# A change to a kernel

A Trainium2 kernel in Tile. Each change is traced through the code before it is run; then its result is given, and at the end why.

## The inputs

From the reference program:

~~~python
D_MODEL = 1024
BATCH = 1
SEQ = 256
DEPTH = 2
CTX_LEN = 256
GRID_W = 64
N_MIXERS = 4
Q_BLOCK = 128
ROPE_THETA = 10000.0
NORM_EPS = 1e-6
N_MOD = 9
D_FF = 2816
NEG_INF = -1e30
DA_QK_DIM = 64
DA_HEADS = D_MODEL // (2 * DA_QK_DIM)
DA_V_DIM = 2 * DA_QK_DIM
DA_QKV = 2 * DA_HEADS * 2 * DA_QK_DIM + DA_HEADS * DA_V_DIM
GA_HEAD_DIM = 128
GA_HEADS = D_MODEL // GA_HEAD_DIM
GA_KV_HEADS = 2
MLA_HEADS = 16
MLA_Q_RANK = 256
MLA_KV_RANK = 128
MLA_NOPE_DIM = 64
MLA_ROPE_DIM = 32
MLA_V_DIM = 64
SWA_HEAD_DIM = 64
SWA_HEADS = D_MODEL // SWA_HEAD_DIM
SWA_KV_HEADS = 2
WINDOW = 128
BAND = Q_BLOCK + 2 * WINDOW
ROPE_THETA_2 = 500000.0
ROPE_DIM = 16
DSA_HEADS = 8
DSA_HEAD_DIM = 64
DSA_NOPE_DIM = DSA_HEAD_DIM - ROPE_DIM
DSA_KV_RANK = 128
DSA_V_DIM = 64
IDX_HEADS = 4
IDX_DIM = 64
INDEX_TOPK = 256
SB_HEADS = 8
SB_HEAD_DIM = 64
ML_HEADS = 4
ML_HEAD_DIM = 128
ML_CHUNK = 64
ML_CONV = 4
N_BRANCHES = 3
BRANCH_WIDTH = 512
DSA_Q_WIDTH = DSA_HEADS * DSA_HEAD_DIM
def setup_inputs(seed=0):
    out = dict(first_inputs(seed))
    for name, value in second_inputs(seed + 1).items():
        if name != "x":
            out[name + "_2"] = value
    return out
def setup_inputs(seed=0):
    import zlib
    import numpy as np
    out = dict(_drawn_inputs(seed))
    spreads = {}
    factors = {'da_subln': 4.095,
     'ga_q_norm': 8.0,
     'ga_k_norm': 8.0,
     'dsa_kv_norm_w_2': 8.0,
     'ml_i_bias_2': 182.065,
     'ml_f_bias_2': 3.047,
     'ml_norm_w_2': 8.0,
     'norm_w_2': 4.714,
     'final_norm_w_2': 22.691}
    for name, (base, spread) in spreads.items():
        noise = np.random.default_rng([zlib.crc32(name.encode()), seed]).standard_normal(out[name].shape)
        drawn = base * np.exp(spread * noise) if base else spread * noise
        out[name] = __import__('jax').numpy.asarray(drawn.astype(out[name].dtype))
    for name, factor in factors.items():
        out[name] = (out[name] * factor).astype(out[name].dtype)
    return out
~~~

## The kernel

This version passes the check below. Parts that the changes do not touch are left out, as marked.

~~~python
import numpy as np
import concourse.bass as bass
from concourse import mybir
F32 = mybir.dt.float32
F32R = mybir.dt.float32r
AF = mybir.ActivationFunctionType
ALU = mybir.AluOpType
AX = mybir.AxisListType
PSUM = bass.MemoryType.PSUM
D = 1024
KC = 8
DFF = 2816
EPS = 1e-6
LAMBDA_INIT = 0.8 - 0.6
PSUM_TAGS = ({"p": 2, "s": 2, "a": 2, "o": 1, "f": 1}, {"p": 2, "s": 2, "a": 1, "b": 3})
PSUM_OF = {}
for _t, _n in (("p", "psq psk psv pstok psvec pscond"), ("s", "psS psst pslam"), ("ps", "psg psy psG"), ("o", "pso psR"),
               ("f", "psada"), ("of", "psQ psO"), ("a", "psrot psvt pspt psot psadt psqs")):
    PSUM_OF.update({(0, n): _t for n in _n.split()})
for _t, _n in (("p", "psp psckv"), ("s", "psL psI psR psst psol"), ("a", "psrot psvec psiw psct psuk psqa psdt psya psf"),
               ("b", "pstk psz psC psyb pscm psmS psn psyc psgt")):
    PSUM_OF.update({(1, n): _t for n in _n.split()})
SBUF_TAGS = ({"y": 9, "t": 3, "P": 4},
             {"d": 10, "e": 7, "m": 7, "t": 1, "th": 2, "E": 3, "br": 4, "mg": 3, "z": 2, "mix": 4})
SBUF_OF = {}
for _t, _n in (("y", "y q kk v"), ("t", "sg g adasb vT trot osq o ksq qsq lr lp vr crow csil"), ("P", "P0 P1 PT P adaw"),
               ("d", "kz iq kR sc csq ck dq qa olat dPT ya"), ("e", "sbq sbk sbv sbvt yb"), ("m", "mlu mlth mlv wt hn yc"),
               ("th", "th tho uk ukT"), ("E", "rl dE"), ("br", "bh bl"), ("mg", "mg"), ("z", "z"), ("mix", "acc")):
    SBUF_OF.update({n: _t for n in _n.split()})
PASSES = ((0, 6), (6, 14), (14, 22))
HALF = (slice(0, 256), slice(256, 512))
def rows_of(ap, p=128):
    return ap.rearrange("(k p) c -> p k c", p=p)
class Block:
    def __init__(self, tc, I, out, probe=None):
        self.tc, self.nc, self.I, self.out, self.probe = tc, tc.nc, I, out, probe
        self.turns, self.feeds = {}, []
    def load(self, src, nk, cols):
        raw = self.rawp.tile([128, 8, 256], F32, name="raw", tag="raw")
        self.nc.sync.dma_start(raw[:, 0:nk, 0:cols], src.rearrange("(k p) c -> p k c", p=128))
        return raw
    def unit(self, raw, nk, c0, cols=128):
        nc = self.nc
        wh = self.wp.tile([128, 8, cols], F32R, name="wh", tag=f"wh{cols}")
        wl = self.wp.tile([128, 8, cols], F32R, name="wl", tag=f"wl{cols}")
        r = raw[:, 0:nk, c0:c0 + cols]
        nc.scalar.copy(wh[:, 0:nk, :], r)
        nc.vector.tensor_sub(wl[:, 0:nk, :], r, wh[:, 0:nk, :].bitcast(F32))
        return wh, wl
    def mm3(self, ps, w, k, xh, xl, first, last):
        mm = self.nc.tensor.matmul
        wh, wl = w
        mm(ps, lhsT=wh[:, k, :], rhs=xh, start=first, stop=False)
        mm(ps, lhsT=wh[:, k, :], rhs=xl, start=False, stop=False)
        mm(ps, lhsT=wl[:, k, :], rhs=xh, start=False, stop=last)
    def split(self, hi, lo, src):
        self.nc.scalar.copy(hi, src)
        self.nc.vector.tensor_sub(lo, src, hi.bitcast(F32))
    def setup(self):
        nc, I, cp = self.nc, self.I, self.cp
        self.ident = cp.tile([128, 128], F32, name="ident")
        nc.sync.dma_start(self.ident, I['k_ident'])
        self.ones = cp.tile([128, 128], F32, name="ones")
        nc.vector.memset(self.ones, 1.0)
        self.perm2 = cp.tile([128, 128], F32, name="perm2")
        self.neghalf = cp.tile([128, 16], F32, name="neghalf")
        nc.vector.memset(self.neghalf, -0.5)
        crow = self.t2("crow")[0:16, 0:128]
        nc.scalar.dma_start(crow[0:8, :], I['c'].rearrange("o (k p) -> (o k) p", p=128))
        nc.scalar.dma_start(crow[8:16, :], I['c_ctx'].rearrange("(k p) -> k p", p=128))
        csil = self.t2("csil")[0:16, 0:128]
        nc.scalar.activation(csil, crow, AF.Silu)
        ps = self.pst("pscond")
        nc.tensor.transpose(ps[:, 0:16], csil, self.ident[0:16, 0:16])
        self.cst = cp.tile([128, 8, 32], F32, name="cst")
        nc.vector.memset(self.cst, 0.0)
        nc.vector.tensor_copy(self.cst[:, :, 0:2], ps[:, 0:16].rearrange("p (c k) -> p k c", c=2))
        self.adab = self.vecs([I['ada_b'][i].rearrange("(r p) -> r p", p=128) for i in range(2)], "adab")
        self.ng = self.vecs([I['norm_g'].rearrange("i j (r p) -> (i j r) p", p=128)], "ng")
        self.mT = [cp.tile([128, 72, 2], F32, name=f"mT{i}") for i in range(2)]
    def more_vecs(self, ws, name):
        v = self.vecs([a for _, a in ws], name)
        o = 0
        for n, a in ws:
            self.col[n] = v[:, o:o + a.shape[0]]
            o += a.shape[0]
    def vecs(self, aps, name):
        nc = self.nc
        n = sum(a.shape[0] for a in aps)
        dst = (self.small if self.phase else self.cp).tile([128, n], F32, name=name)
        o = 0
        todo = list(aps)
        while todo:
            rows = self.t2("vr")
            r = 0
            while todo and r + todo[0].shape[0] <= 128:
                a = todo.pop(0)
                nc.scalar.dma_start(rows[r:r + a.shape[0], 0:128], a)
                r += a.shape[0]
# ... lines 100 to 102 left out
            o += r
        return dst
    def adaln(self, i, grp, whole=False):
        nc = self.nc
        cols = min(2048, 9 * D - grp * 2048)
        nj = cols // 512
        st = {}
        def load(k):
            src = self.I['ada_w'][i, k * 128:(k + 1) * 128, grp * 2048:grp * 2048 + cols]
            if whole:
                rv = self.rawp.tile([128, 8, 256], F32, name="raw", tag="raw").rearrange("p a b -> p (a b)")
                nc.sync.dma_start(rv[:, 0:cols], src)
                st[k] = [rv[:, 512 * j:512 * (j + 1)] for j in range(nj)]
            else:
                st[k] = [self.t2("adaw") for j in range(nj)]
                for j in range(nj):
                    nc.sync.dma_start(st[k][j], src[:, 512 * j:512 * (j + 1)])
        def step(k):
            if k == 0:
                st['ps'] = self.pst("psada")
            for j in range(nj):
                nc.tensor.matmul(st['ps'][32 * j:32 * j + 32, :], lhsT=self.cst[:, k, :], rhs=st[k][j],
                                 start=k == 0, stop=k == 7, tile_position=(0, 32 * j))
        def finish():
            np_ = 32 * nj
            sb = self.t2("adasb")
            nc.vector.tensor_copy(sb[0:np_, :], st['ps'][0:np_, :])
            pt = self.pst("psadt")
            for q in range(4):
                nc.tensor.transpose(pt[:, q * 128:q * 128 + np_], sb[0:np_, q * 128:(q + 1) * 128], self.ident[0:np_, 0:np_])
            for q in range(4):
                src = pt[:, q * 128:q * 128 + np_].rearrange("p (j r) -> p j r", r=32)[:, :, 0:2]
                c0 = grp * 16 + q
                dst = self.mT[i][:, c0:c0 + 4 * nj - 3:4, :]
                b = self.adab[:, 72 * i + c0:72 * i + c0 + 4 * nj - 3:4].unsqueeze(2).to_broadcast([128, nj, 2])
                nc.vector.tensor_tensor(dst, src, b, ALU.add)
        return ([lambda: load(0)] + [lambda k=k: (step(k), load(k + 1)) for k in range(7)] + [lambda: (step(7), finish())])
    def gtab(self, i, kind, k):
        nc = self.nc
        t = self.gp.tile([128, 8, 2], F32, name="gt", tag="gt")
        if kind == 'pre':
            j, gi, add, mul = k + 1, {0: 0, 3: 2, 6: 4}[k], 1.0, 1.0
        else:
            j, gi, add, mul = k + 2, {0: 1, 3: 3, 6: 5}[k], 0.0, (1.0 if k == 3 else 0.5)
        g = self.ng[:, (i * 6 + gi) * 8:(i * 6 + gi) * 8 + 8].unsqueeze(2).to_broadcast([128, 8, 2])
        nc.vector.tensor_scalar(t, self.mT[i][:, j * 8:j * 8 + 8, :], add, mul, ALU.add, ALU.mult)
        nc.vector.tensor_tensor(t, t, g, ALU.mult)
        return t
    def rstd_rows(self, acc, n=256, mean=1.0 / D):
        nc = self.nc
        nt = n // 128
        ps = self.pst("psst")
        for t in range(nt):
            nc.tensor.matmul(ps[:, t:t + 1], lhsT=acc[:, t * 128:(t + 1) * 128], rhs=self.ones[:, 0:1])
        var = self.tp.tile([128, 4], F32, name="var", tag="var", bufs=4)
        nc.vector.tensor_scalar(var[:, 0:nt], ps[:, 0:nt], mean, EPS, ALU.mult, ALU.add)
        rs = self.tp.tile([128, 4], F32, name="rs", tag="rs", bufs=4)
        nc.gpsimd.tensor_tensor(rs[:, 0:nt], var[:, 0:nt], self.neghalf[:, 0:nt], ALU.pow)
        R = self.pst("psR")
        for t in range(nt):
            dg = self.tp.tile([128, 128], F32, name="dg", tag="dg", bufs=4)
            nc.vector.tensor_scalar(dg, self.ident, rs[:, t:t + 1], None, ALU.mult)
            nc.tensor.matmul(R[:, t * 128:(t + 1) * 128], lhsT=self.ones, rhs=dg)
        return R
    def sumsq(self, src_of, hf, tag):
        nc = self.nc
        acc = self.tp.tile([128, 256], F32, name="acc", tag=tag, bufs=2)
        for c in range(KC):
            if c == 0:
                nc.scalar.activation(acc, src_of(c), AF.Square)
            else:
                sq = self.tp.tile([128, 256], F32, name="sq", tag="sq", bufs=2)
                nc.scalar.activation(sq, src_of(c), AF.Square)
                nc.vector.tensor_add(acc, acc, sq)
        return acc
    def post_norm(self, hf, G):
        nc = self.nc
        s = HALF[hf]
        acc = self.sumsq(lambda c: self.y[c][:, s], hf, "acc")
        R = self.rstd_rows(acc)
        for c in range(KC):
            t = self.tp.tile([128, 256], F32, name="t", tag="t", bufs=4)
            nc.vector.scalar_tensor_tensor(t, self.y[c][:, s], G[:, c, hf:hf + 1], R[:, 0:256], ALU.mult, ALU.mult)
            (nc.vector if c % 2 else nc.gpsimd).tensor_tensor(self.h[hf][c], self.h[hf][c], t, ALU.add)
    def pre_norm(self, hf, G, mT, k):
        nc = self.nc
        s = HALF[hf]
        acc = self.sumsq(lambda c: self.h[hf][c], hf, "acc")
        R = self.rstd_rows(acc)
        for c in range(KC):
            t = self.tp.tile([128, 256], F32, name="t", tag="t", bufs=4)
            g = G[:, c, hf:hf + 1] if mT is not None else G[:, c:c + 1]
            nc.vector.scalar_tensor_tensor(t, self.h[hf][c], g, R[:, 0:256], ALU.mult, ALU.mult)
            if mT is None:
                nc.scalar.copy(self.xh[c][:, s], t)
                nc.vector.tensor_sub(self.xl[c][:, s], t, self.xh[c][:, s].bitcast(F32))
            else:
                B = mT[:, k * 8 + c, hf:hf + 1]
                nc.scalar.activation(self.xh[c][:, s], t, AF.Identity, bias=B)
                nc.vector.scalar_tensor_tensor(self.xl[c][:, s], t, B, self.xh[c][:, s].bitcast(F32), ALU.add, ALU.subtract)
    def new_x(self, n=512):
        self.xh = [self.xp.tile([128, n], F32R, name=f"xh{c}", tag=f"xh{c}") for c in range(KC)]
        self.xl = [self.xp.tile([128, n], F32R, name=f"xl{c}", tag=f"xl{c}") for c in range(KC)]
    def new_y(self):
        self.y = [self.t2("y") for c in range(KC)]
    def ffn(self, i, f, halves, done, fill=()):
        nc, I = self.nc, self.I
        w_in, w_out = I['ffn_w_in'][i, f], I['ffn_w_out'][i, f]
        n = 256 * len(halves)
        self.new_y()
        self.fill = list(fill)
        self.places = DFF // 128 + 4 * len(PASSES) - 2
        for pi, (p0, p1) in enumerate(PASSES):
            nk = p1 - p0
            gh, gl = {}, {}
            for c in range(p0, p1, 2):
                rg = self.load(w_in[:, c * 128:c * 128 + 256], 8, 256)
                ru = self.load(w_in[:, DFF + c * 128:DFF + c * 128 + 256], 8, 256)
                tiles = []
                order = []
                for j in range(2):
                    for raw in (rg, ru):
                        w = self.unit(raw, 8, j * 128)
                        ps = self.pst("psg")
                        tiles.append((w, ps))
                if c == 0:
                    for hf in halves:
                        s = HALF[hf]
                        for k in range(KC):
                            for w, ps in tiles:
                                self.mm3(ps[:, s], w, k, self.xh[k][:, s], self.xl[k][:, s], k == 0, k == 7)
                for j in range(2):
                    if c > 0:
                        for w, ps in tiles[2 * j:2 * j + 2]:
                            for k in range(KC):
                                self.mm3(ps[:, 0:n], w, k, self.xh[k][:, 0:n], self.xl[k][:, 0:n], k == 0, k == 7)
                    pg, pu = tiles[2 * j][1], tiles[2 * j + 1][1]
                    sg = self.t2("sg")
                    nc.scalar.activation(sg[:, 0:n], pg[:, 0:n], AF.Silu)
                    g = self.t2("g")
                    nc.vector.tensor_mul(g[:, 0:n], sg[:, 0:n], pu[:, 0:n])
                    a = self.sp.tile([128, 512], F32R, name="gh", tag="slot")
                    b = self.sp.tile([128, 512], F32R, name="gl", tag="slot")
                    nc.vector.tensor_copy(a[:, 0:n], g[:, 0:n])
                    nc.vector.tensor_sub(b[:, 0:n], g[:, 0:n], a[:, 0:n].bitcast(F32))
                    gh[c + j], gl[c + j] = a, b
                    self.place()
            last = pi == len(PASSES) - 1
            self.wout(w_out[p0 * 128:p1 * 128], [gh[k] for k in range(p0, p1)], [gl[k] for k in range(p0, p1)], halves,
                      pi == 0, done if last else None)
    def place(self):
        n = -(-len(self.fill) // max(self.places, 1))
        self.places -= 1
        for _ in range(n):
            self.fill.pop(0)()
    def wout(self, w, oh, ol, halves, first, done=None):
        nc, nk = self.nc, len(oh)
        n = 256 * len(halves)
        split = done is not None and len(halves) == 2
        for cp, cols in ((0, 2), (2, 2), (4, 4)) if split else ((0, 2), (2, 2), (4, 2), (6, 2)):
            us = []
            for c in range(cp, cp + cols, 2):
                raw = self.load(w[:, c * 128:c * 128 + 256], nk, 256)
                us += [self.unit(raw, nk, j * 128) for j in range(2)]
            for s in ([HALF[h] for h in halves] if cols == 4 else [slice(0, n)]):
                for j in range(cols):
                    ps = self.pst("psy")[:, 0:s.stop - s.start]
                    y = self.y[cp + j][:, s]
                    for k in range(nk):
                        self.mm3(ps, us[j], k, oh[k][:, s], ol[k][:, s], k == 0, k == nk - 1)
                    if first:
                        nc.scalar.copy(y, ps)
                    else:
                        nc.vector.tensor_add(y, y, ps)
                if cols == 4:
                    done(s.start // 256)
            if cols == 2:
                self.place()
        if done and not split:
            done(0)
    def proj(self, ps, w, xs, sls, nk=8):
        for s in sls:
            for k in range(nk):
                self.mm3(ps[:, s], w, k, xs[0][k][:, s], xs[1][k][:, s], k == 0, k == nk - 1)
    def t2(self, name, dt=F32):
        tag = SBUF_OF[name]
        return self.yp.tile([128, 512], dt, name=name, tag=tag, bufs=SBUF_TAGS[self.phase][tag])
    def pst(self, name):
        key = (self.phase, name)
        n = self.turns[key] = self.turns.get(key, -1) + 1
        tag = PSUM_OF[key][n % len(PSUM_OF[key])]
        return self.psA.tile([128, 512], F32, name=name, tag=tag, bufs=PSUM_TAGS[self.phase][tag])
    def tiny(self, name, n=8):
        return self.tp.tile([128, 16], F32, name=name, tag="tiny", bufs=32)[:, 0:n]
    def rope(self, x, n, perm, cs):
        nc = self.nc
        ps = self.pst("psrot")
        nc.tensor.matmul(ps[:, 0:n * 256], lhsT=perm, rhs=x)
        v = lambda a: a.rearrange("p (n t) -> p n t", t=256)
        cos = cs[:, 0:1, :].to_broadcast([128, n, 256])
        sin = cs[:, 1:2, :].to_broadcast([128, n, 256])
        tr = self.t2("trot")
        nc.vector.tensor_tensor(v(tr[:, 0:n * 256]), v(ps[:, 0:n * 256]), sin, ALU.mult)
        nc.gpsimd.tensor_tensor(v(x), v(x), cos, ALU.mult)
        nc.vector.tensor_add(x, x, tr[:, 0:n * 256])
    def load_cs(self, name):
        t = self.cp.tile([128, 2, 256], F32, name="cs", tag="cs")
        self.nc.sync.dma_start(t, self.I[name])
        return t
    def rsqrt(self, ss, n, mean, name):
        nc = self.nc
        var = self.tiny("var" + name, n)
        nc.vector.tensor_scalar(var, ss, mean, EPS, ALU.mult, ALU.add)
        rs = self.tiny("rs" + name, n)
        nc.gpsimd.tensor_tensor(rs, var, self.neghalf[:, 0:n], ALU.pow)
        return rs
    def da(self, done):
        nc, I = self.nc, self.I
        w = I['da_w_in'][0]
        self.perm2 = self.cp.tile([128, 128], F32, name="perm2")
        nc.scalar.dma_start(self.perm2, I["k_perm2"])
        self.col = {}
        self.more_vecs((('da_subln', I['da_subln']), ('ga_q_norm', I['ga_q_norm']), ('ga_k_norm', I['ga_k_norm'])), "misc1")
        cs = self.load_cs('k_cs_da')
        lr = self.t2("lr")[0:1, 0:256]
        nc.sync.dma_start(lr, I['da_lambda'].rearrange("o a b -> o (a b)"))
        l4 = lr.rearrange("o (a b) -> o a b", b=64)
        lp = self.t2("lp")[0:1, 0:128].rearrange("o (a b) -> o a b", b=64)
        nc.vector.tensor_mul(lp, l4[:, 0:4:2, :], l4[:, 1:4:2, :])
        ls = self.cp.tile([1, 4], F32, name="ls")
        nc.vector.tensor_reduce(ls[:, 0:2], lp, AX.X, ALU.add)
        nc.scalar.activation(ls[:, 0:2], ls[:, 0:2], AF.Exp)
        nc.vector.tensor_sub(ls[:, 2:3], ls[:, 1:2], ls[:, 0:1])
        nc.vector.tensor_scalar(ls[:, 2:3], ls[:, 2:3], -LAMBDA_INIT, None, ALU.add)
        pl = self.pst("pslam")
        nc.tensor.matmul(pl[:, 0:1], lhsT=self.ones[0:1, :], rhs=ls[:, 2:3])
        lam = self.cp.tile([128, 2], F32, name="lam")
        nc.vector.memset(lam[:, 0:1], 1.0)
        nc.vector.tensor_copy(lam[:, 1:2], pl[:, 0:1])
        sub = self.cp.tile([128, 1], F32, name="sub")
        nc.vector.tensor_scalar(sub, self.col['da_subln'], 1.0 - LAMBDA_INIT, None, ALU.mult)
        us = {}
        def front(h):
            if h % 2 == 0:
                raws = [self.load(w[:, g * 1024 + h * 128:g * 1024 + h * 128 + 256], 8, 256) for g in range(3)]
                for j in range(2):
                    us[h + j] = [self.unit(raw, 8, j * 128) for raw in raws]
            pqkv = [self.pst(n) for n in ("psq", "psk", "psv")]
            for s in (HALF if h == 0 else (slice(0, 512),)):
                for ps, u in zip(pqkv, us[h]):
                    self.proj(ps, u, (self.xh, self.xl), [s])
            q, kk = self.t2("q"), self.t2("kk")
            nc.scalar.mul(q, pqkv[0], 0.125)
            nc.scalar.copy(kk, pqkv[1])
            v = self.vtok(pqkv[2], self.t2("v"))
            self.rope(q[:, 0:256], 1, self.perm2, cs)
            self.rope(kk[:, 0:256], 1, self.perm2, cs)
            return q, kk, v
        oh, ol = [], []
        nxt = front(0)
        for h in range(8):
            cur = nxt
            if h < 7:
                nxt = front(h + 1)
            a, b = self.da_head(cur, lam, sub)
            oh.append(a)
            ol.append(b)
        self.new_y()
        self.wout(I['da_w_out'][0], oh, ol, (0, 1), True, done)
    def vtok(self, psv, v):
        nc = self.nc
        vT = self.t2("vT")
        nc.scalar.copy(vT, psv)
        pt = self.pst("psvt")
        for t in range(4):
            nc.tensor.transpose(pt[:, t * 128:(t + 1) * 128], vT[:, t * 128:(t + 1) * 128], self.ident)
        nc.vector.tensor_copy(v, pt)
        return v
    def da_head(self, qkv, lam, sub):
        nc = self.nc
        q, kk, v = qkv
        po = self.pst("pso")
        for qt in range(4):
            nk = 512 if qt < 2 else 256
            k0 = 512 - nk
            S = [self.pst("psS") for c in range(2)]
            nm = self.tiny("nm", 2)
            for c in range(2):
                r = slice(64 * c, 64 * c + 64)
                nc.tensor.matmul(S[c][:, 0:nk], lhsT=q[r, qt * 128:qt * 128 + 128], rhs=kk[r, k0:512])
            for c in range(2):
                nc.vector.tensor_reduce(nm[:, c:c + 1], S[c][:, 0:nk], AX.X, ALU.max, negate=True)
            sm = self.tiny("sm", 2)
            P = [self.t2("P0"), self.t2("P1")]
            for c in range(2):
                nc.scalar.activation(P[c][:, 0:nk], S[c][:, 0:nk], AF.Exp, bias=nm[:, c:c + 1], accum_out=sm[:, c:c + 1])
            rr = self.tiny("rr", 2)
            nc.vector.reciprocal(rr, sm)
            nc.vector.tensor_mul(rr, rr, lam)
            nc.vector.tensor_scalar(P[0][:, 0:nk], P[0][:, 0:nk], rr[:, 0:1], None, ALU.mult)
            nc.vector.scalar_tensor_tensor(P[0][:, 0:nk], P[1][:, 0:nk], rr[:, 1:2], P[0][:, 0:nk], ALU.mult, ALU.add)
            pt = self.pst("pspt")
            for kt in range(nk // 128):
                nc.tensor.transpose(pt[:, kt * 128:(kt + 1) * 128], P[0][:, kt * 128:(kt + 1) * 128], self.ident)
            PT = self.t2("PT")
            nc.scalar.copy(PT[:, 0:nk], pt[:, 0:nk])
            for kt in range(nk // 128):
                vk = k0 + kt * 128
                nc.tensor.matmul(po[:, qt * 128:qt * 128 + 128], lhsT=PT[:, kt * 128:(kt + 1) * 128],
                                 rhs=v[:, vk:vk + 128], start=kt == 0, stop=kt == nk // 128 - 1)
        o = self.t2("o")
        sq = self.t2("osq")
        ss = self.tiny("ss", 4)
        v4 = lambda a: a.rearrange("p (t d) -> p t d", d=128)
        nc.scalar.activation(sq, po, AF.Square)
        nc.vector.tensor_reduce(ss, v4(sq), AX.X, ALU.add)
        rs = self.rsqrt(ss, 4, 1.0 / 128, "o")
        nc.vector.tensor_tensor(v4(o), v4(po), rs.unsqueeze(2).to_broadcast([128, 4, 128]), ALU.mult)
        pt = self.pst("psot")
        for t in range(4):
            nc.tensor.transpose(pt[:, t * 128:(t + 1) * 128], o[:, t * 128:(t + 1) * 128], self.ident)
        a = self.sp.tile([128, 512], F32R, name="oh", tag="slot")
        b = self.sp.tile([128, 512], F32R, name="ol", tag="slot")
        nc.scalar.activation(a, pt, AF.Identity, scale=sub)
        nc.vector.scalar_tensor_tensor(b, pt, sub, a.bitcast(F32), ALU.mult, ALU.subtract)
        return a, b
    def ga(self, done):
        nc, I = self.nc, self.I
        w = I['ga_w_in'][0]
        cs = self.load_cs('k_cs_ga')
        gq, gk = self.col['ga_q_norm'], self.col['ga_k_norm']
        rk = self.load(w[:, 1024:1280], 8, 256)
        rv = self.load(w[:, 1280:1536], 8, 256)
        us = [[self.unit(raw, 8, j * 128) for raw in (rk, rv)] for j in range(2)]
        kvps = [[self.pst("psk"), self.pst("psv")] for j in range(2)]
        for hf in range(2):
            for j in range(2):
                for ps, u in zip(kvps[j], us[j]):
                    self.proj(ps, u, (self.xh, self.xl), [HALF[hf]])
        kv = []
        for j in range(2):
            psk, psv = kvps[j]
            k = self.sp.tile([128, 512], F32, name="gk", tag="slot")
            sq = self.t2("ksq")
            nc.scalar.activation(sq, psk, AF.Square)
            R = self.rstd_rows(sq, 512, 1.0 / 128)
            nc.scalar.activation(k, psk, AF.Identity, scale=gk)
            nc.vector.tensor_tensor(k, k, R[:, 0:512], ALU.mult)
            self.rope(k[:, 0:256], 1, self.perm2, cs)
            v = self.vtok(psv, self.sp.tile([128, 512], F32, name="gv", tag="slot"))
            kv.append((k, v))
        us = {}
        def front(h):
            if h % 2 == 0:
                raw = self.load(w[:, h * 128:h * 128 + 256], 8, 256)
                for j in range(2):
                    us[h + j] = self.unit(raw, 8, j * 128)
            psq = self.pst("psq")
            self.proj(psq, us[h], (self.xh, self.xl), [HALF[0]])
            q = self.t2("q")[:, 0:256]
            nc.scalar.activation(q, psq[:, 0:256], AF.Identity, scale=gq)
            sq = self.t2("qsq")
            nc.scalar.activation(sq[:, 0:256], psq[:, 0:256], AF.Square)
            pss = self.pst("psqs")
            for t in range(2):
                nc.tensor.matmul(pss[:, t:t + 1], lhsT=sq[:, t * 128:(t + 1) * 128], rhs=self.ones[:, 0:1])
            rq = self.rsqrt(pss[:, 0:2], 2, 1.0 / 128, "q")
            nc.vector.tensor_scalar(rq, rq, 128.0 ** -0.5, None, ALU.mult)
            self.rope(q, 1, self.perm2, cs)
            return q, rq
        def back(q, rq, k, v):
            nm, sm, rr = self.tiny("nm", 2), self.tiny("sm", 2), self.tiny("rr", 2)
            Ps = []
            S = [self.pst("psS") for t in range(2)]
            for t in range(2):
                nc.tensor.matmul(S[t], lhsT=q[:, t * 128:(t + 1) * 128], rhs=k)
                nc.vector.tensor_reduce(nm[:, t:t + 1], S[t], AX.X, ALU.max, negate=True)
            nc.vector.tensor_mul(nm, nm, rq)
            for t in range(2):
                P = self.t2("P")
                nc.scalar.activation(P, S[t], AF.Exp, bias=nm[:, t:t + 1], scale=rq[:, t:t + 1],
                                     accum_out=sm[:, t:t + 1])
                Ps.append(P)
            nc.vector.reciprocal(rr, sm)
            for t in range(2):
                nc.vector.tensor_scalar(Ps[t], Ps[t], rr[:, t:t + 1], None, ALU.mult)
            po = self.pst("pso")
            for kp in range(2):
                pt = self.pst("pspt")
                for kt in range(2):
                    for t in range(2):
                        nc.tensor.transpose(pt[:, kt * 256 + t * 128:kt * 256 + t * 128 + 128],
                                            Ps[t][:, (2 * kp + kt) * 128:(2 * kp + kt) * 128 + 128], self.ident)
                PT = self.t2("PT")
                nc.scalar.copy(PT, pt)
                for kt in range(2):
                    kk = 2 * kp + kt
                    nc.tensor.matmul(po[:, 0:256], lhsT=v[:, kk * 128:(kk + 1) * 128], rhs=PT[:, kt * 256:(kt + 1) * 256],
                                     start=kk == 0, stop=kk == 3)
            ab = self.sp.tile([128, 512], F32R, name="ohl", tag="slot")
# ... lines 503 to 506 left out
        nxt = front(0)
# ... lines 508 to 515 left out
        self.wout(I['ga_w_out'][0], oh, ol, (0,), True, done)
    def pair(self, raw, nk=8, x=None, c0=0):
        xh, xl = x or (self.xh, self.xl)
        ps = self.pst("psp")
        us = [self.unit(raw, nk, c0 + j * 128) for j in range(2)]
        for j in range(2):
            for k in range(nk):
                self.mm3(ps[:, j * 256:(j + 1) * 256], us[j], k, xh[k], xl[k], k == 0, k == nk - 1)
        return ps
    def silu_gate(self, ps, name):
        nc = self.nc
        th = self.t2("th")
        nc.scalar.activation(th, ps, AF.Tanh, scale=0.5)
        z = self.t2(name)
        nc.vector.scalar_tensor_tensor(z, th, 1.0, ps, ALU.add, ALU.mult)
        return z
    def branch_split(self, src):
        a, b = self.t2("bh", F32R), self.t2("bl", F32R)
        self.nc.vector.tensor_copy(a, src)
        self.nc.vector.tensor_sub(b, src, a.bitcast(F32))
        return a, b
    def hybrid(self, l):
# ... lines 538 to 545 left out
        rc = self.big.tile([128, 8, 76], F32, name="rc", tag="rc")
        nc.sync.dma_start(rc[:, :, 0:68], rows_of(w_in[:, 912:980]))
        nc.sync.dma_start(rc[:, :, 68:76], rows_of(w_in[:, 5076:5084]))
        rm = [self.big.tile([128, 8, 128], F32, name="rm", tag=t) for t in ("sbz", "sbe")]
# ... lines 550 to 554 left out
        ps = self.pst("psp")
# ... lines 556 to 562 left out
        ps = self.pair(self.load(w_in[:, 656:912], 8, 256))
        nc.scalar.copy(iq, ps)
        cs = self.cs2
# ... lines 566 to 570 left out
        iw = self.small.tile([128, 2, 4], F32, name="iw")
# ... lines 572 to 577 left out
        ig = self.small.tile([4, 256], F32, name="ig")
        fg = self.small.tile([4, 256], F32, name="fg")
# ... lines 580 to 588 left out
        R = self.rstd_rows(sq[:, 0:256], 256, 1.0 / 128)
# ... lines 590 to 607 left out
        uv = self.big.tile([128, 8, 64], F32, name="uv", tag="uv")
# ... lines 609 to 615 left out
        for cp in range(2):
# ... lines 617 to 628 left out
            for t in range(2):
                nk = 128 * (t + 1)
                L = [self.pst("psL")[:, 0:2 * nk].rearrange("p (h k) -> p h k", k=nk) for e in range(2)]
# ... lines 632 to 638 left out
                E = []
# ... lines 640 to 650 left out
                for st in range(t + 1):
# ... lines 652 to 654 left out
                    PT = self.t2("dPT")
# ... lines 656 to 700 left out
        for dp in range(4):
            for i in range(2):
                a = self.xp.tile([128, 256], F32R, name=f"xh{2 * dp + i}", tag=f"xh{2 * dp + i}")
                b = self.xp.tile([128, 256], F32R, name=f"xl{2 * dp + i}", tag=f"xl{2 * dp + i}")
# ... lines 705 to 716 left out
        nk = 128 * (t + 1)
        ps = [self.pst("psI").rearrange("p (h k) -> p h k", h=2) for e in range(2)]
# ... lines 719 to 737 left out
    def tok_rows(self, src, dst_of, n=2):
        nc = self.nc
        for t in range(2):
            pt = self.pst("pstk")
            for c in range(4):
                nc.tensor.transpose(pt[:, c * 128:(c + 1) * 128], src[c // 2][:, (c % 2) * 256 + t * 128:(c % 2) * 256 + t * 128 + 128], self.ident)
            dst_of(t, pt)
    def stick(self, l):
# ... lines 746 to 758 left out
        for hg in range(2):
            z = self.big.tile([128, 4, 384], F32, name="sbz", tag="sbz")
            e = self.big.tile([128, 4, 384], F32, name="sbe", tag="sbe")
# ... lines 762 to 799 left out
    def mlstm(self, l, ig, fg):
# ... lines 801 to 803 left out
        qk = []
# ... lines 805 to 824 left out
        va = self.big.tile([128, 2, 4, 129], F32, name="va", tag="va")
        nc.gpsimd.memset(va[:, :, :, 128:129], 1.0)
        self.tok_rows(v, lambda t, pt: nc.vector.tensor_copy(va[:, t, :, 0:128], pt.rearrange("p (h d) -> p h d", d=128)))
        sm4 = lambda n: self.small.tile([4, 256], F32, name=n)
# ... lines 829 to 844 left out
        gm = self.small.tile([128, 2, 8], F32, name="gm")
# ... lines 846 to 848 left out
        for hp in range(2):
            pso = self.pst("psyc")
            for hh in range(2):
# ... lines 852 to 871 left out
                st = self.tp.tile([128, 2, 6], F32, name="bst", tag="bst")
                mv = self.tp.tile([128, 2, 2], F32, name="bmv", tag="bmv")
# ... lines 874 to 896 left out
    def final(self):
        nc = self.nc
        acc = self.sumsq(lambda c: self.h[0][c], 0, "acc")
        R = self.rstd_rows(acc)
        G = self.col['final']
        o = [self.big.tile([128, 1024], F32, name=f"fo{t}", tag=("sbz", "sbe")[t]) for t in range(2)]
        for c4 in range(2):
            ps = [self.pst(n) for n in ("psz", "psC")]
            for c in range(c4 * 4, c4 * 4 + 4):
                t_ = self.tp.tile([128, 256], F32, name="t", tag="t", bufs=4)
# ... lines 907 to 909 left out
            for t in range(2):
                nc.scalar.copy(o[t][:, c4 * 512:(c4 + 1) * 512], ps[t])
        for t in range(2):
            nc.sync.dma_start(self.out[0, t * 128:(t + 1) * 128, :], o[t])
    def load_tokens(self):
        nc, I = self.nc, self.I
        self.h = [[self.hp.tile([128, 256], F32, name=f"hx{c}") for c in range(KC)],
                  [self.hcp.tile([128, 256], F32, name=f"hc{c}") for c in range(KC)]]
        for t in range(4):
            src = I['x'] if t < 2 else I['ctx']
            for c4 in range(2):
                rv = self.sp.tile([128, 512], F32, name="tok", tag="slot")
# ... lines 922 to 925 left out
                for c in range(4):
                    nc.vector.tensor_copy(self.h[t // 2][c4 * 4 + c][:, (t % 2) * 128:(t % 2 + 1) * 128], ps[:, c * 128:(c + 1) * 128])
    def between(self, post, pre):
        st = {}
        def done(hf):
            if not st:
                st['post'] = self.gtab(post[0], 'post', post[1])
                if pre:
                    st['pre'] = self.gtab(pre[0], 'pre', pre[1])
                    self.new_x()
            self.post_norm(hf, st['post'])
            if pre:
                self.pre_norm(hf, st['pre'], self.mT[pre[0]], pre[1])
        return done
    def first_block(self):
        both = (0, 1)
        fill = lambda *gs: sum([self.adaln(i, g) for i, g in gs], [])
        for f in self.adaln(0, 0, True):
            f()
        self.load_tokens()
        G = self.gtab(0, 'pre', 0)
        self.new_x()
        for hf in both:
            self.pre_norm(hf, G, self.mT[0], 0)
        self.ffn(0, 0, both, self.between((0, 0), (0, 3)), fill((0, 1), (0, 2), (0, 3), (0, 4)))
        self.dumph('h1_0')
        self.da(self.between((0, 3), (0, 6)))
        self.dump('ya_0', self.y)
        self.ffn(0, 1, both, self.between((0, 6), (1, 0)), fill((1, 0), (1, 1)))
        self.dumph('h3_0')
        self.ffn(1, 0, both, self.between((1, 0), (1, 3)), fill((1, 2), (1, 3), (1, 4)))
        self.ga(self.between((1, 3), (1, 6)))
        self.ffn(1, 1, (0,), self.between((1, 6), None))
        self.dumph('h3_1')
    def run(self):
        tc, nc, I = self.tc, self.nc, self.I
        from contextlib import ExitStack
        with ExitStack() as es:
            pool = lambda name, bufs, st=es, **kw: st.enter_context(tc.tile_pool(name=name, bufs=bufs, **kw))
# ... lines 965 to 967 left out
            with ExitStack() as e1:
                self.phase, self.fill, self.places = 0, [], 0
                self.psA = pool("ps", 1, e1, space=PSUM)
                self.wp = pool("w", 5, e1)
                self.rawp = pool("raw", 3, e1)
                self.hcp = pool("hc", 1, e1)
                self.xp = pool("x", 1, e1)
                self.gp = pool("gt", 3, e1)
                self.sp = pool("slot", 16, e1)
                self.yp = pool("y", 1, e1)
                self.setup()
# ... lines 979 to 993 left out
    def setup2(self):
# ... lines 995 to 1000 left out
        self.negones = self.small.tile([128, 128], F32, name="negones")
        nc.vector.memset(self.negones, -1.0)
        for n in ("permh", "negtri", "sel4"):
            src = I["k_" + n]
            t = self.small.tile(list(src.shape), F32, name=n)
            nc.scalar.dma_start(t, src)
            setattr(self, n, t)
        self.cs2 = self.small.tile([128, 2, 256], F32, name="cs2")
        nc.sync.dma_start(self.cs2, I['k_cs_2'])
        self.gbias = self.small.tile([4, 2, 2], F32, name="gbias")
# ... lines 1011 to 1013 left out
        self.one4 = self.small.tile([4, 1], F32, name="one4")
        nc.vector.memset(self.one4, 1.0)
        self.zero4 = self.small.tile([4, 1], F32, name="zero4")
        nc.vector.memset(self.zero4, 0.0)
    def dump(self, name, tiles):
        if self.probe and name in self.probe:
            d = self.probe[name]
            for c, t in enumerate(tiles):
                t = t.bitcast(F32) if t.dtype == F32R else t
                self.nc.sync.dma_start(d[c * 128:(c + 1) * 128, :], t[:, 0:d.shape[1]])
    def dump2(self, name, tiles):
        if self.probe and name in self.probe:
            d = self.probe[name]
            for c in range(4):
                self.nc.sync.dma_start(d[c * 128:(c + 1) * 128, :], tiles[c // 2][:, (c % 2) * 256:(c % 2) * 256 + 256])
    def dumph(self, name):
        if self.probe and name in self.probe:
            d = self.probe[name]
            for hf in range(d.shape[1] // 256):
                for c in range(KC):
                    self.nc.sync.dma_start(d[c * 128:(c + 1) * 128, HALF[hf]], self.h[hf][c])
_INS = ['x', 'c', 'ctx', 'c_ctx', 'ada_w', 'ada_b', 'norm_g', 'ffn_w_in', 'ffn_w_out', 'da_w_in', 'da_lambda', 'da_subln',
# ... lines 1036 to 1038 left out
def constants():
# ... lines 1040 to 1042 left out
    def axial(dim):
        n = dim // 4
        fr = (f(10000.0) ** (-np.arange(n, dtype=f) / f(n))).astype(f)
        row, colp = (pos // 64).astype(f), (pos % 64).astype(f)
        ang = np.concatenate([row[:, None] * fr, colp[:, None] * fr], -1).astype(f)
        ang = np.tile(np.repeat(ang, 2, axis=1), (1, 128 // dim)).T
        return np.ascontiguousarray(np.stack([np.cos(ang), np.sin(ang)], 1).astype(f))
# ... lines 1050 to 1055 left out
    k['k_cs_2'] = np.ascontiguousarray(np.stack([np.tile(c, (2, 1)), np.tile(s, (2, 1))], 1))
# ... lines 1057 to 1070 left out
def arrays(inputs):
    a = {n: np.ascontiguousarray(inputs[n]) for n in _INS}
    a.update(constants())
    return a
def kernel(**inputs):
    import concourse.bacc as bacc
    import concourse.tile as tile
    from concourse.bass_utils import run_bass_kernel_spmd
    nc = bacc.Bacc("TRN2", target_bir_lowering=False, num_devices=1)
    arrs = {f"in_{n}": a for n, a in arrays(inputs).items()}
    I = {n[3:]: nc.dram_tensor(n, a.shape, mybir.dt.from_np(a.dtype), kind="ExternalInput").ap() for n, a in arrs.items()}
    out = nc.dram_tensor("out_0", (1, 256, D), F32, kind="ExternalOutput").ap()
    with tile.TileContext(nc) as tc:
        Block(tc, I, out).run()
    r = run_bass_kernel_spmd(nc, [arrs], core_ids=[0])
    return r.results[0]["out_0"]
~~~

## The check

Each version is built for the chip and then run in the instruction-level simulator with its race detector on. The run must end, and the outputs must be finite and agree with the reference within bounds. A version can fail by a data race, a semaphore race, a deadlock, NaN or inf, wrong values, a read of memory that it has not written, or a refusal by the build. The simulator fills memory that was never written with NaN and refuses most reads of bytes that still belong to an earlier tile. Tile gives a tile its slot at its first write; tiles of one tag take their slots in the order in which the code first writes them, while other ready work may be reordered; a deadlock over slots is found when the kernel is built. The race detector takes semaphore waits and drains, with what follows from them, as order. Queue order serves between TensorE's matmuls and transposes, except in the row-tile case below; on another engine it does not order a compute instruction's write after an earlier compute instruction's read, whatever the distance. It also counts as data races, when nothing orders them, two engines on one PSUM bank and 32-partition quadrant, reads included; two matmuls from different row tiles of one tiling mode into one bank and quadrant; and two Pool instructions in which different Q7 cores both read or both write the same 16 partitions, the cores being counted from each operand's start partition. A wait on an engine's compute instruction covers its earlier compute instructions. Most reads of SBUF or PSUM bytes last written under another tensor's name are refused, padding included.

## Change 1, to the kernel above

~~~diff
--- before.py
+++ after.py
@@ -20,10 +20,10 @@
 for _t, _n in (("p", "psp psckv"), ("s", "psL psI psR psst psol"), ("a", "psrot psvec psiw psct psuk psqa psdt psya psf"),
                ("b", "pstk psz psC psyb pscm psmS psn psyc psgt")):
     PSUM_OF.update({(1, n): _t for n in _n.split()})
-SBUF_TAGS = ({"y": 9, "t": 3, "P": 4},
+SBUF_TAGS = ({"y": 10, "t": 4, "P": 4, "W": 4},
              {"d": 10, "e": 7, "m": 7, "t": 1, "th": 2, "E": 3, "br": 4, "mg": 3, "z": 2, "mix": 4})
 SBUF_OF = {}
-for _t, _n in (("y", "y q kk v"), ("t", "sg g adasb vT trot osq o ksq qsq lr lp vr crow csil"), ("P", "P0 P1 PT P adaw"),
+for _t, _n in (("y", "y q qh ql kh kl v"), ("W", "adaw"), ("t", "q0 k0 sg g adasb vT trot osq o ksq qsq lr lp vr crow csil"), ("P", "P0 P1 PT P"),
                ("d", "kz iq kR sc csq ck dq qa olat dPT ya"), ("e", "sbq sbk sbv sbvt yb"), ("m", "mlu mlth mlv wt hn yc"),
                ("th", "th tho uk ukT"), ("E", "rl dE"), ("br", "bh bl"), ("mg", "mg"), ("z", "z"), ("mix", "acc")):
     SBUF_OF.update({n: _t for n in _n.split()})
@@ -121,12 +121,15 @@
             if k == 0:
                 st['ps'] = self.pst("psada")
             for j in range(nj):
-                nc.tensor.matmul(st['ps'][32 * j:32 * j + 32, :], lhsT=self.cst[:, k, :], rhs=st[k][j],
-                                 start=k == 0, stop=k == 7, tile_position=(0, 32 * j))
+                self.tc.keep_in_program_order(
+                    nc.tensor.matmul(st['ps'][32 * j:32 * j + 32, :], lhsT=self.cst[:, k, :], rhs=st[k][j],
+                                     start=k == 0, stop=k == 7, tile_position=(0, 32 * j)))
+        def take():
+            st['sb'] = self.t2("adasb")
+            nc.vector.tensor_copy(st['sb'][0:32 * nj, :], st['ps'][0:32 * nj, :])
         def finish():
             np_ = 32 * nj
-            sb = self.t2("adasb")
-            nc.vector.tensor_copy(sb[0:np_, :], st['ps'][0:np_, :])
+            sb = st['sb']
             pt = self.pst("psadt")
             for q in range(4):
                 nc.tensor.transpose(pt[:, q * 128:q * 128 + np_], sb[0:np_, q * 128:(q + 1) * 128], self.ident[0:np_, 0:np_])
@@ -136,7 +139,7 @@
                 dst = self.mT[i][:, c0:c0 + 4 * nj - 3:4, :]
                 b = self.adab[:, 72 * i + c0:72 * i + c0 + 4 * nj - 3:4].unsqueeze(2).to_broadcast([128, nj, 2])
                 nc.vector.tensor_tensor(dst, src, b, ALU.add)
-        return ([lambda: load(0)] + [lambda k=k: (step(k), load(k + 1)) for k in range(7)] + [lambda: (step(7), finish())])
+        return ([lambda: load(0)] + [lambda k=k: (step(k), load(k + 1)) for k in range(7)] + [lambda: (step(7), take()), finish])
     def gtab(self, i, kind, k):
         nc = self.nc
         t = self.gp.tile([128, 8, 2], F32, name="gt", tag="gt")
@@ -251,7 +254,7 @@
             self.wout(w_out[p0 * 128:p1 * 128], [gh[k] for k in range(p0, p1)], [gl[k] for k in range(p0, p1)], halves,
                       pi == 0, done if last else None)
     def place(self):
-        n = -(-len(self.fill) // max(self.places, 1))
+        n = -(-len(self.fill) // max(self.places, 1)) if self.fill else 0
         self.places -= 1
         for _ in range(n):
             self.fill.pop(0)()
@@ -280,6 +283,17 @@
                 self.place()
         if done and not split:
             done(0)
+    def feed(self, n):
+        while n and self.feeds:
+            try:
+                next(self.feeds[0])
+                n -= 1
+            except StopIteration:
+                self.feeds.pop(0)
+    def proj_steps(self, ps, w, xs, n, nk=8):
+        for k in range(nk):
+            self.mm3(ps[:, 0:n], w, k, xs[0][k][:, 0:n], xs[1][k][:, 0:n], k == 0, k == nk - 1)
+            yield
     def proj(self, ps, w, xs, sls, nk=8):
         for s in sls:
             for k in range(nk):
@@ -341,38 +355,64 @@
         nc.vector.tensor_copy(lam[:, 1:2], pl[:, 0:1])
         sub = self.cp.tile([128, 1], F32, name="sub")
         nc.vector.tensor_scalar(sub, self.col['da_subln'], 1.0 - LAMBDA_INIT, None, ALU.mult)
-        us = {}
+        raws, us, qkv = {}, {}, {}
+        def load(p):
+            raws[p] = [self.load(w[:, g * 1024 + p * 256:g * 1024 + p * 256 + 256], 8, 256) for g in range(3)]
         def front(h):
-            if h % 2 == 0:
-                raws = [self.load(w[:, g * 1024 + h * 128:g * 1024 + h * 128 + 256], 8, 256) for g in range(3)]
-                for j in range(2):
-                    us[h + j] = [self.unit(raw, 8, j * 128) for raw in raws]
-            pqkv = [self.pst(n) for n in ("psq", "psk", "psv")]
-            for s in (HALF if h == 0 else (slice(0, 512),)):
-                for ps, u in zip(pqkv, us[h]):
-                    self.proj(ps, u, (self.xh, self.xl), [s])
-            q, kk = self.t2("q"), self.t2("kk")
-            nc.scalar.mul(q, pqkv[0], 0.125)
-            nc.scalar.copy(kk, pqkv[1])
-            v = self.vtok(pqkv[2], self.t2("v"))
-            self.rope(q[:, 0:256], 1, self.perm2, cs)
-            self.rope(kk[:, 0:256], 1, self.perm2, cs)
-            return q, kk, v
+            us = [self.unit(raws[h // 2][g], 8, (h % 2) * 128) for g in range(3)]
+            ps = [self.pst("psq"), self.pst("psk")]
+            ready = []
+            if h == 0:
+                for s in HALF:
+                    for g in range(2):
+                        self.proj(ps[g], us[g], (self.xh, self.xl), [s])
+            for g in range(3):
+                if g == 2:
+                    ps.append(self.pst("psv"))
+                for k in range(KC):
+                    if h == 0 and g < 2:
+                        break
+                    self.mm3(ps[g], us[g], k, self.xh[k], self.xl[k], k == 0, k == 7)
+                    if k == 3 and ready:
+                        ready.pop(0)()
+                    yield
+                if g < 2:
+                    ready.append(self.da_qk(ps[g], "qk"[g], 0.125 if g == 0 else 1.0, cs, qkv.setdefault(h, [])))
+            for f in ready:
+                f()
+            if h % 2 and h < 7:
+                load(h // 2 + 1)
+            vT = self.t2("vT")
+            nc.scalar.copy(vT, ps[2])
+            qkv[h].append(self.vtok(vT, self.t2("v")))
+            yield
         oh, ol = [], []
-        nxt = front(0)
+        load(0)
+        for _ in front(0):
+            pass
+        self.places = 32
         for h in range(8):
-            cur = nxt
             if h < 7:
-                nxt = front(h + 1)
-            a, b = self.da_head(cur, lam, sub)
+                self.feeds.append(front(h + 1))
+            a, b = self.da_head(qkv.pop(h), lam, sub)
+            self.feed(99)
             oh.append(a)
             ol.append(b)
         self.new_y()
         self.wout(I['da_w_out'][0], oh, ol, (0, 1), True, done)
-    def vtok(self, psv, v):
-        nc = self.nc
-        vT = self.t2("vT")
-        nc.scalar.copy(vT, psv)
+    def da_qk(self, ps, name, scale, cs, out):
+        nc = self.nc
+        x = self.t2(name + "0")
+        nc.scalar.mul(x, ps, scale)
+        def rest():
+            self.rope(x[:, 0:256], 1, self.perm2, cs)
+            a, b = self.t2(name + "h", F32R), self.t2(name + "l", F32R)
+            nc.scalar.copy(a, x)
+            nc.vector.tensor_sub(b, x, a.bitcast(F32))
+            out.append((a, b))
+        return rest
+    def vtok(self, vT, v):
+        nc = self.nc
         pt = self.pst("psvt")
         for t in range(4):
             nc.tensor.transpose(pt[:, t * 128:(t + 1) * 128], vT[:, t * 128:(t + 1) * 128], self.ident)
@@ -380,16 +420,20 @@
         return v
     def da_head(self, qkv, lam, sub):
         nc = self.nc
-        q, kk, v = qkv
+        (qh, ql), (kh, kl), v = qkv
         po = self.pst("pso")
         for qt in range(4):
             nk = 512 if qt < 2 else 256
             k0 = 512 - nk
+            qs = slice(qt * 128, qt * 128 + 128)
             S = [self.pst("psS") for c in range(2)]
             nm = self.tiny("nm", 2)
-            for c in range(2):
-                r = slice(64 * c, 64 * c + 64)
-                nc.tensor.matmul(S[c][:, 0:nk], lhsT=q[r, qt * 128:qt * 128 + 128], rhs=kk[r, k0:512])
+            for i, (a, b) in enumerate(((qh, kh), (qh, kl), (ql, kh))):
+                for c in range(2):
+                    r = slice(64 * c, 64 * c + 64)
+                    nc.tensor.matmul(S[c][:, 0:nk], lhsT=a[r, qs], rhs=b[r, k0:512], start=i == 0, stop=i == 2)
+            self.feed(4)
+            self.place()
             for c in range(2):
                 nc.vector.tensor_reduce(nm[:, c:c + 1], S[c][:, 0:nk], AX.X, ALU.max, negate=True)
             sm = self.tiny("sm", 2)
@@ -406,9 +450,10 @@
                 nc.tensor.transpose(pt[:, kt * 128:(kt + 1) * 128], P[0][:, kt * 128:(kt + 1) * 128], self.ident)
             PT = self.t2("PT")
             nc.scalar.copy(PT[:, 0:nk], pt[:, 0:nk])
+            self.feed(2)
             for kt in range(nk // 128):
                 vk = k0 + kt * 128
-                nc.tensor.matmul(po[:, qt * 128:qt * 128 + 128], lhsT=PT[:, kt * 128:(kt + 1) * 128],
+                nc.tensor.matmul(po[:, qs], lhsT=PT[:, kt * 128:(kt + 1) * 128],
                                  rhs=v[:, vk:vk + 128], start=kt == 0, stop=kt == nk // 128 - 1)
         o = self.t2("o")
         sq = self.t2("osq")
@@ -449,7 +494,9 @@
             nc.scalar.activation(k, psk, AF.Identity, scale=gk)
             nc.vector.tensor_tensor(k, k, R[:, 0:512], ALU.mult)
             self.rope(k[:, 0:256], 1, self.perm2, cs)
-            v = self.vtok(psv, self.sp.tile([128, 512], F32, name="gv", tag="slot"))
+            vT = self.t2("vT")
+            nc.scalar.copy(vT, psv)
+            v = self.vtok(vT, self.sp.tile([128, 512], F32, name="gv", tag="slot"))
             kv.append((k, v))
         us = {}
         def front(h):
@@ -947,13 +994,14 @@
         self.new_x()
         for hf in both:
             self.pre_norm(hf, G, self.mT[0], 0)
-        self.ffn(0, 0, both, self.between((0, 0), (0, 3)), fill((0, 1), (0, 2), (0, 3), (0, 4)))
+        self.ffn(0, 0, both, self.between((0, 0), (0, 3)), fill((0, 1), (0, 2)))
         self.dumph('h1_0')
+        self.fill = fill((0, 3), (0, 4), (1, 0), (1, 1), (1, 2), (1, 3), (1, 4))
         self.da(self.between((0, 3), (0, 6)))
         self.dump('ya_0', self.y)
-        self.ffn(0, 1, both, self.between((0, 6), (1, 0)), fill((1, 0), (1, 1)))
+        self.ffn(0, 1, both, self.between((0, 6), (1, 0)))
         self.dumph('h3_0')
-        self.ffn(1, 0, both, self.between((1, 0), (1, 3)), fill((1, 2), (1, 3), (1, 4)))
+        self.ffn(1, 0, both, self.between((1, 0), (1, 3)))
         self.ga(self.between((1, 3), (1, 6)))
         self.ffn(1, 1, (0,), self.between((1, 6), None))
         self.dumph('h3_1')
~~~

### Trace

1. The hunks in order.
- Tags: `y` 9 to 10, `t` 3 to 4, new `W` of 4 for `adaw`; names `q0 k0 qh ql kh kl` added, `kk` dropped.
- `adaln`: the matmuls are wrapped in `keep_in_program_order`; the copy out of `psada` moves into `take()`, and `finish` becomes its own item.
- `place`: a guard for an empty fill.
- `feed` and `proj_steps` are new; `proj_steps` is not called.
- `da`: `front` is a generator, `load(p)` fetches raws, `da_qk` splits q and k into F32R halves, and `vtok` takes `vT`.
- `da_head`: scores come from three F32R products; `feed(4)`, `place()` and `feed(2)` are inserted.
- `ga`: makes `vT` itself.
- `first_block`: seven adaln groups move into `da`.

2. Space in phase 0, bytes per partition.
- `wh128` and `wl128`: 2·5·4096 = 40960. `raw`: 3·8192 = 24576. `hx` and `hc`: 16384. `xh` and `xl`: 16·2048 = 32768. `gt`: 192. `slot`: 32768. `yp`: 22·2048 = 45056, where it was 32768. Subtotal 192704.
- The printed `tp` tags: t 4096, sq 2048, acc 2048, dg 2048, var 128, rs 128, tiny 2048, about 192 for bst and bmv: 12736, giving 205440.
- `cp`: ident, ones and perm2 1536, neghalf 64, cst 1024, adab 576, ng 384, mT 1152, cs 2048, about 128 for the small ones: 6912, giving 212352.
- The Trainium skill gives about 208 KiB usable, about 212,800 bytes. Some 450 to 500 bytes remain. The pool lines in `run` and some `tp` users are left out, so the printed lines indicate a narrow fit but do not prove it.

3. Does `W` starve? An item runs `step(k), load(k + 1)`. Four tiles go in, four matmuls read them, and the next four follow. Group 4 has 9216 − 8192 = 1024 columns, so nj = 2 and two tiles. The next chain's `load(0)` comes after `step(7)`. No tile waits for a later reader.

4. Does `psada` (tag `f`, one bank) wait on itself? `take()` reads it before the next chain's `step(0)` asks for a new one. The four column tiles write quadrants 0–31, 32–63, 64–95 and 96–127, all with row position 0. `first_mm` clears per bank and quadrant, so the four accumulations stay separate, and no second group opens there between k = 0 and k = 7. The matmuls that `da` puts between them target other tags.

5. Do the fill counts empty out in time? The first ffn has 20 items (10 per group) and 32 places: ceil(20/32) = 1 each, empty after 20. In `da`, 70 items meet 8·4 = 32 places: three at the first, then falling, and the last call with places = 1 takes all that remain. `wout` then calls `place` with an empty list, giving n = 0. The following `ffn` overwrites an empty `self.fill`, so nothing is lost.

6. Are modulation columns ready when read? Group g writes columns 16g to 16g+15, so j = 2g and 2g+1; group 4, with nj = 2, writes only columns 64 to 71, so j = 8. After the first ffn j = 2, 3, 4 are read, from groups 1 and 2: filled. After `da`, j = 5, 6, 7: groups 2 and 3, the latter filled inside the heads before `wout`. After the second ffn, j = 8 and layer 1's j = 0, 1: all filled in `da`. No unwritten column of `mT` is read.

7. `y` slots. A head keeps qh, ql, kh, kl, v: five. While head 0 runs, front(1) takes five more: ten. front(2) starts after `feed(99)` has closed front(1) and head 0 has finished its reads. The same count holds for front(7) beside head 6. `new_y` takes eight after head 7. Ten slots suffice; nine would have needed reordering.

8. `t` slots. For h = 0, `ready` holds both q and k: q0, k0 and trot make three, then vT. For h = 4, q0 lives from the end of g = 0 to k = 3 of g = 1, before k0 is written; with trot that is two. At a head's end osq is last read before o is first written, and vT in `feed(99)` comes after them. Four slots are never exceeded in code order, so no cycle follows.

9. Generator order. front yields 8·3 + 1 = 25 times; a head feeds 4·6 = 24, and `feed(99)` ends it. `out` gets the q pair at k = 3 of g = 1, the k pair at k = 3 of g = 2, then v, which fits `(qh, ql), (kh, kl), v`. For h = 0 the loops for g < 2 break, q's rest runs at k = 3 of g = 2, k's in the trailing loop: the same order.

10. Raws and weights. `load(0)` brings three raws; front(0) and front(1) use halves 0 and 128; the end of front(1) calls `load(1)`, and h = 3 and 5 load 2 and 3. Three `raw` slots fit. A front makes three units against five slots.

11. PSUM in `da`. Tag `p`: psq, psk, then psv; psq was emptied by the `nc.scalar.mul` before psv's first write. Tag `a`: psrot, psvt, pspt, psadt and psot are each written and read before another of them stays open, since `feed(2)` comes after the PT copy and `place()` before pspt. `pso` keeps its own bank throughout, and no po group is open during a feed. Total 2+2+2+1+1 = 8 banks.

12. Row tiles. `a[r, qs]` with r = 0–63 and 64–127 lies in two row tiles, but c = 0 writes S[0] and c = 1 writes S[1], different banks. The three products into one S share a row tile, where queue order serves. A bank's next user follows the reduce and exp that read it, a wait that covers both.

13. Numbers and operands. qh·kh + qh·kl + ql·kh drops only ql·kl, as `mm3` does. `start=i == 0` and `stop=i == 2` bracket each bank. The F32R tiles are written by `scalar.copy` and `tensor_sub` under their own names before the matmuls. q's 0.125 is applied once, k gets 1.0, and rope touches only columns 0:256 as before. `ga` still finds `q` in tag `y`, and its `vT` copy precedes `vtok`.

14. Weighing. No race, cycle or unwritten read appears in the printed code. The remaining risks are the narrow space of step 2, and `keep_in_program_order`, whose definition is not printed; forcing those matmuls in code order makes no cycle by steps 3, 4 and 8. The riskiest new access is `psada` left open across heads, closed by `take()` ahead of the next chain. The forecast is that the version passes, with refusal for space as the main alternative.

Verdict before the run: it passes the check (chance of passing: 73 in 100).

### Result

The version passed the check.

## Why change 1 passed

A near version read memory that it had not written, or went out of bounds:

~~~text
RuntimeError: Attempt to read data for psum tensor psq_3389 (id: 105) accessed memory that's potentially conflicting with
  - psy_2781 (line 307, 
~~~

From that version to this one:

~~~diff
--- before.py
+++ after.py
@@ -122,6 +122,7 @@
                 st['ps'] = self.pst("psada")
             for j in range(nj):
-                nc.tensor.matmul(st['ps'][32 * j:32 * j + 32, :], lhsT=self.cst[:, k, :], rhs=st[k][j],
-                                 start=k == 0, stop=k == 7, tile_position=(0, 32 * j))
+                self.tc.keep_in_program_order(
+                    nc.tensor.matmul(st['ps'][32 * j:32 * j + 32, :], lhsT=self.cst[:, k, :], rhs=st[k][j],
+                                     start=k == 0, stop=k == 7, tile_position=(0, 32 * j)))
         def take():
             st['sb'] = self.t2("adasb")
@@ -362,20 +363,18 @@
             ps = [self.pst("psq"), self.pst("psk")]
             ready = []
+            if h == 0:
+                for s in HALF:
+                    for g in range(2):
+                        self.proj(ps[g], us[g], (self.xh, self.xl), [s])
             for g in range(3):
                 if g == 2:
                     ps.append(self.pst("psv"))
                 for k in range(KC):
-                    if h == 0:
+                    if h == 0 and g < 2:
                         break
                     self.mm3(ps[g], us[g], k, self.xh[k], self.xl[k], k == 0, k == 7)
                     if k == 3 and ready:
-                        ready.pop()()
+                        ready.pop(0)()
                     yield
-                if h == 0 and g == 1:
-                    for s in HALF:
-                        for g2 in range(2):
-                            self.proj(ps[g2], us[g2], (self.xh, self.xl), [s])
-                if h == 0 and g == 2:
-                    self.proj(ps[2], us[2], (self.xh, self.xl), [slice(0, 512)])
                 if g < 2:
                     ready.append(self.da_qk(ps[g], "qk"[g], 0.125 if g == 0 else 1.0, cs, qkv.setdefault(h, [])))
~~~

The easiest break is head 0's first read of `psq`. `da_qk` issues `nc.scalar.mul(x, ps, scale)` when called; only the rope and split wait in `rest`. For h = 0 the loop breaks at k = 0 for g = 0 and 1, so nothing inside it writes those banks. The block `if h == 0: for s in HALF: for g in range(2): self.proj(...)`, placed ahead of the g loop, fills both before `da_qk` reads them. `psv` is written by the `mm3` loop at g = 2, which no longer breaks.

The near version ran those projections under `if h == 0 and g == 1`, after `da_qk` had been called for g = 0. The scalar copy therefore came before any write to `psq`. `psy` alternates over tags `p` and `s`, and `psq` takes `p`, so the bank still carried `psy` bytes. The message names both tensors.

The deciding rule comes from the check and the message: most reads of bytes last written under another tensor's name are refused, and this scalar copy's read of `psq` was one. `pop(0)` also matters in this version: at k = 3 of g = 2 both rests are queued, and q must enter `qkv` first. In the near version h = 0 never reached that pop. The message does not implicate the ordering wrapper.

On a chip. No chip run of this version is shown, and a pass in the simulator leaves that open.

The trace in hindsight. The forecast was right. Step 9 comes closest to deciding it: it follows the h = 0 breaks and the q, k, v order. It never cites the early `proj` block that writes `psq` and `psk` before `nc.scalar.mul`, so the main risk was only partly closed.

Step 7 is false: "While head 0 runs, front(1) takes five more: ten" and "nine would have needed reordering". The head makes 4·6 = 24 feeds, and v is written on the 25th advance, in `feed(99)`. Four tiles are added during the head, nine in all, and nine needs no reordering.

The pass settles the space doubt of step 2, which rested on left-out pool lines, and the build's acceptance of `keep_in_program_order`, whose definition was unseen.

To carry over. When a loop becomes a generator with a special first trip, check that each immediate read of a PSUM tile, such as the copy inside `da_qk`, follows that trip's own writes, and that deferred work still runs in the order its results are unpacked.
